# A change to a kernel

A Trainium2 kernel in Tile. Each change is traced through the code before it is run; then its result is given, and at the end why.

## The inputs

From the reference program:

~~~python
D_MODEL = 1024
BATCH = 1
SEQ = 256
DEPTH = 1
N_META = 16
BLOCK_Q = 128
EPS = 1e-6
MLA_HEADS = 8
MLA_Q_RANK = 256
MLA_KV_RANK = 256
MLA_NOPE_DIM = 64
MLA_ROPE_DIM = 32
MLA_V_DIM = 64
MLA_QK_DIM = MLA_NOPE_DIM + MLA_ROPE_DIM
ROPE_THETA = 10000.0
DIFF_HEADS = 4
DIFF_HEAD_DIM = 64
DIFF_V_DIM = 2 * DIFF_HEAD_DIM
DIFF_QK_WIDTH = DIFF_HEADS * 2 * DIFF_HEAD_DIM
DIFF_V_WIDTH = DIFF_HEADS * DIFF_V_DIM
NUM_BUCKETS = 32
MAX_DISTANCE = 128
_S1 = MLA_Q_RANK
_S2 = _S1 + MLA_KV_RANK
_S3 = _S2 + MLA_ROPE_DIM
_S4 = _S3 + DIFF_QK_WIDTH
_S5 = _S4 + DIFF_QK_WIDTH
IN_WIDTH = _S5 + DIFF_V_WIDTH
IN_SPLITS = (_S1, _S2, _S3, _S4, _S5)
MIX_WIDTH = MLA_HEADS * MLA_V_DIM + DIFF_V_WIDTH
PEER_HEADS = 8
PEER_N_KEYS = 128
PEER_N_EXPERTS = PEER_N_KEYS * PEER_N_KEYS
PEER_TOPK = 16
PEER_QUERY_DIM = 256
PEER_SUBKEY_DIM = PEER_QUERY_DIM // 2
PEER_CHUNK = 128
MEM_LEN = 256
HEAD_DIM = 64
CONV_CH = D_MODEL // 4
MOBA_WIDTH = D_MODEL // 2
GLA_WIDTH = D_MODEL // 4
def setup_inputs(seed=0):
    out = dict(first_inputs(seed))
    for name, value in second_inputs(seed + 1).items():
        if name != "x":
            out[name + "_2"] = value
    return out
def setup_inputs(seed=0):
    import zlib
    import numpy as np
    out = dict(_drawn_inputs(seed))
    spreads = {}
    factors = {'mla_q_norm': 5.27,
     'mla_kv_norm': 4.521,
     'mla_qk_norm_q': 5.222,
     'mla_qk_norm_k': 5.171,
     'sc_conv_b_2': 6.914,
     'gla_b_gate_2': 8.0,
     'gla_norm_g_2': 4.787,
     'norm_xattn_g_2': 8.0,
     'norm_mem_g_2': 8.0,
     'ffn_conv_b_2': 27.752,
     'norm_ffn_g_2': 8.0}
    for name, (base, spread) in spreads.items():
        noise = np.random.default_rng([zlib.crc32(name.encode()), seed]).standard_normal(out[name].shape)
        drawn = base * np.exp(spread * noise) if base else spread * noise
        out[name] = __import__('jax').numpy.asarray(drawn.astype(out[name].dtype))
    for name, factor in factors.items():
        out[name] = (out[name] * factor).astype(out[name].dtype)
    return out
~~~

## The kernel

This version passes the check below. Parts that the changes do not touch are left out, as marked.

~~~python
import math
from contextlib import ExitStack
import numpy as np
import concourse.bass as bass
import concourse.tile as tile
from concourse import mybir
F32 = mybir.dt.float32
F32R = mybir.dt.float32r
F16 = mybir.dt.float16
U32 = mybir.dt.uint32
AF = mybir.ActivationFunctionType
OP = mybir.AluOpType
AX = mybir.AxisListType
TABLED = (AF.Exp, AF.Sqrt, AF.Gelu, AF.Silu, AF.Ln)
EPS = 1e-6
P = 128
NM = 16
T = 256
S = NM + T
D = 1024
KD = D // P
NEG = -1e30
FF = 2752
NF = 22
NSLOT = 96
ORDER = "dk dk k k dk k k dk k v k v v dq q q dq q q dq q q dq q q dk dk dk dk q dq dq dq dq"
AREA = {"s1": 16384, "s2": 6656, "s3": 6656}
def _plan():
    g = []
    def add(name, n, first=0):
        g.extend((name, i) for i in range(first, first + n))
    for name, n, first in (("ckv", 2, 0), ("kr", 1, 0), ("cq", 2, 0), ("dk", 2, 0), ("ukn", 1, 0), ("dk", 2, 2),
                           ("uv", 1, 0), ("dq", 1, 0), ("uq", 1, 0), ("dq", 2, 1), ("uq", 1, 1), ("dq", 1, 3),
                           ("dv", 4, 0), ("woa", 4, 0), ("wob", 4, 0), ("wq", 16, 0)):
        add(name, n, first)
    add("u", NSLOT)
    for j in range(0, P - NSLOT, 2):
        add("v", 2, j)
        add("u", 2, NSLOT + j)
    add("v", NSLOT, P - NSLOT)
    for name, n in (("xk", 2), ("glr", 1), ("gk", 1), ("gq", 1), ("mk", 4), ("mq", 4), ("mv", 4), ("gv", 2),
                    ("go", 2), ("cc", 2), ("ch", 2), ("cb", 2), ("wob2", 4), ("woa2", 4), ("xq", 2), ("xv", 2),
                    ("xo", 2)):
        add(name, n)
    for f in range(NF):
        g += [("ua", f), ("ug", f)] + [("dn", f - 1)] * (f > 0)
    g.append(("dn", NF - 1))
    return g
PLAN = _plan()
def _stat(w):
    k, m = w.shape
    b = w.reshape(k // P, P, m // P, P).transpose(2, 0, 1, 3).reshape(-1, 8, P, P)
    return b.transpose(0, 2, 1, 3)
def _mov(w):
    k, n = w.shape
    j = 1024 // n
    return w.reshape(k // (P * j), j, P, n).transpose(0, 2, 1, 3)
_SWAP = np.concatenate([np.arange(16, 32), np.arange(0, 16)])
def _pad_cols(w, n):
    return np.concatenate([w, np.zeros((w.shape[0], n - w.shape[1]), w.dtype)], 1)
def _units(i):
    w = i["w_in"][0]
    uq = i["mla_w_uq"][0].reshape(256, 8, 96)
    ukv = i["mla_w_ukv"][0].reshape(256, 8, 128)
    kr = w[:, 512:544]
    kr = np.concatenate([kr, kr[:, _SWAP]] * 2, 1)
    r = uq[:, :, 64:]
    r = np.concatenate([r, r[:, :, _SWAP]], 2)
    even, odd = np.concatenate([uq[:, :, :64], r], 2), np.concatenate([r, uq[:, :, :64]], 2)
    uq = np.concatenate([(odd if h % 2 else even)[:, h] for h in range(8)], 1)
    wo, wo2 = i["w_out"][0], i["w_out_2"][0]
    wo2 = np.concatenate([wo2[768:], wo2[:256], wo2[256:768]], 0)
    w2 = i["w_in_2"][0]
    kv = i["xattn_wkv_2"][0]
    up = i["ffn_w_up_2"][0]
    dn = i["ffn_w_down_2"][0]
    dn = np.concatenate([dn, np.zeros((NF * P - FF, D), dn.dtype)], 0)
    c = np.ascontiguousarray
    return {
        "dk": _stat(w[:, 1056:1568]), "dq": _stat(w[:, 544:1056]), "dv": np.concatenate([_mov(w[:, 1568:1824]), _mov(w[:, 1824:2080])], 0),
        "ckv": _stat(w[:, 256:512]), "kr": _stat(kr), "cq": _stat(w[:, 0:256]),
        "ukn": _stat(c(ukv[:, :, :64]).reshape(256, 512)), "uv": _mov(c(ukv[:, :, 64:]).reshape(256, 512)),
        "uq": _stat(uq), "woa": _stat(wo[:512]), "wob": _stat(wo[512:]),
        "xk": _stat(kv[:, :256]), "xv": _mov(kv[:, 256:]),
        "wq": _stat(i["peer_w_query"][0]),
        "u": i["peer_u"][0].reshape(P, P, KD, P).transpose(0, 3, 2, 1),
        "v": i["peer_v"][0].reshape(P, P, KD, P),
        "mk": _stat(w2[:, 1280:1792]), "mq": _stat(w2[:, 768:1280]), "mv": _mov(w2[:, 1792:2304]),
        "gq": _stat(w2[:, 2304:2432]), "gk": _stat(w2[:, 2432:2560]), "gv": _mov(w2[:, 2560:2816]),
        "go": _mov(w2[:, 2816:3072]), "glr": _stat(_pad_cols(w2[:, 3072:3088], P)),
        "cb": _stat(w2[:, 0:256]), "cc": _stat(w2[:, 256:512]), "ch": _stat(w2[:, 512:768]),
        "woa2": _stat(wo2[:512]), "wob2": _stat(wo2[512:]), "xq": _stat(i["xattn_wq_2"][0]), "xo": _stat(i["xattn_wo_2"][0]),
        "ua": _stat(_pad_cols(up[:, :FF], NF * P)), "ug": _stat(_pad_cols(up[:, FF:], NF * P)),
        "dn": dn.reshape(NF, P, KD, P),
    }
def _cols(v):
    return np.ascontiguousarray(np.reshape(v, (-1, P)).T)
def _vec_list(i):
    def pad(v):
        return np.concatenate([v, np.zeros(P - v.size, v.dtype)])[:, None]
    def halves(v):
        v = np.asarray(v).reshape(-1, 2, FF)
        z = np.zeros((v.shape[0], 2, NF * P - FF), v.dtype)
        return np.concatenate([_cols(np.concatenate([v, z], 2)[a]) for a in range(v.shape[0])], 1)
    two = lambda v: np.concatenate([v, v])[:, None]
    rope = lambda v: np.concatenate([v[64:], v[64:][_SWAP]] * 2)[:, None]
    rb = np.zeros((P, 4), np.float32)
    rb[:32] = i["rel_bias"]
    wg = np.zeros((P, P), np.float32)
    wg[:16] = i["gla_w_gate_2"][0]
    out = [
        ("attn", _cols(i["attn_norm"][0])), ("ffn", _cols(i["ffn_norm"][0])),
        ("qn", _cols(i["mla_q_norm"][0])), ("kvn", _cols(i["mla_kv_norm"][0])),
        ("gqn", two(i["mla_qk_norm_q"][0][:64])), ("gkn", two(i["mla_qk_norm_k"][0][:64])),
        ("gqr", rope(i["mla_qk_norm_q"][0])), ("gkr", rope(i["mla_qk_norm_k"][0])),
        ("dqn", two(i["diff_q_norm"][0])), ("dkn", two(i["diff_k_norm"][0])),
        ("subln", _cols(i["diff_subln"][0])),
        ("lamq", np.concatenate([pad(i["diff_lambda_q1"][0]), pad(i["diff_lambda_q2"][0])], 1)),
        ("lamk", np.concatenate([pad(i["diff_lambda_k1"][0]), pad(i["diff_lambda_k2"][0])], 1)),
        ("relb", rb), ("mem", _cols(i["norm_mem_g_2"][0])), ("mix", _cols(i["norm_mix_g_2"][0])),
        ("xat", _cols(i["norm_xattn_g_2"][0])), ("ffn2", _cols(i["norm_ffn_g_2"][0])),
        ("fin", _cols(i["final_norm_g_2"])),
        ("scw", np.concatenate([_cols(i["sc_conv_w_2"][0][j]) for j in range(3)], 1)),
        ("scb", _cols(i["sc_conv_b_2"][0])), ("gb", _cols(i["gla_b_gate_2"][0])),
        ("gng", two(i["gla_norm_g_2"][0])), ("wg", wg),
        ("fcw", halves(i["ffn_conv_w_2"][0])), ("fcb", halves(i["ffn_conv_b_2"][0])),
    ]
    return out
VEC = {}
_o = 0
for _n, _w in (("attn", 8), ("ffn", 8), ("qn", 2), ("kvn", 2), ("gqn", 1), ("gkn", 1), ("gqr", 1), ("gkr", 1),
               ("dqn", 1), ("dkn", 1), ("subln", 1), ("lamq", 2), ("lamk", 2), ("relb", 4), ("mem", 8), ("mix", 8),
               ("xat", 8), ("ffn2", 8), ("fin", 8), ("scw", 6), ("scb", 2), ("gb", 1), ("gng", 1), ("wg", P),
               ("fcw", 6 * NF), ("fcb", 2 * NF)):
    VEC[_n] = (_o, _w)
    _o += _w
NVEC = _o
def _bucket(d):
    n = np.maximum(d, 0)
    nf = np.maximum(n, 1).astype(np.float32)
    large = 16 + (np.log(nf / np.float32(16)) / np.float32(math.log(8.0)) * np.float32(16)).astype(np.int32)
    return np.where(n < 16, n, np.minimum(large, 31))
NR = 400
def _consts():
    f = np.float32
    p = np.arange(P)
# ... lines 147 to 149 left out
    c["iota"] = np.tile(p.astype(f), (P, 1))
# ... lines 151 to 169 left out
    e["far"] = np.tile(np.where(d >= 0, 0.0, NEG).astype(f), (P, 1))
# ... lines 171 to 173 left out
CST, EAR = {}, {}
# ... lines 175 to 179 left out
def _feat(x):
    return np.ascontiguousarray(x.T.reshape(KD, P, -1).transpose(1, 0, 2))
# ... lines 182 to 199 left out
    def __init__(self, t, view, box, shape, chain, dt):
        self.t, self.view, self.box, self.shape, self.chain, self.dt = t, view, box, tuple(shape), chain, dt
    def _of(self, view):
        off = view.__array_interface__["data"][0] - self.t.base
        p0, f0 = divmod(off, self.t.free)
        f1 = f0 + 1 + sum((n - 1) * s for n, s in zip(view.shape[1:], view.strides[1:]))
        return (p0, p0 + view.shape[0], f0, f1)
    def __getitem__(self, idx):
        if self.view is not None:
            v = self.view[idx]
            return _Ref(self.t, v, self._of(v), v.shape, self.chain + (("i", idx),), self.dt)
        s = np.broadcast_to(np.zeros(1, np.int8), self.shape)[idx].shape
        return _Ref(self.t, None, self.box, s, self.chain + (("i", idx),), self.dt)
    def bitcast(self, dt):
        return _Ref(self.t, self.view, self.box, self.shape, self.chain + (("b", dt),), dt)
    def to_broadcast(self, shape):
        return _Ref(self.t, None, self.box, shape, self.chain + (("t", tuple(shape)),), self.dt)
    def rearrange(self, pattern, shape, **kw):
        return _Ref(self.t, None, self.box, shape, self.chain + (("r", pattern, kw),), self.dt)
    def via(self, fn, shape):
        return _Ref(self.t, None, self.box, shape, self.chain + (("f", fn),), self.dt)
    def real(self):
        a = self.t.tile
        for c in self.chain:
            if c[0] == "i":
                a = a[c[1]]
            elif c[0] == "b":
                a = a.bitcast(c[1])
            elif c[0] == "f":
                a = c[1](a)
            elif c[0] == "t":
                a = a.to_broadcast(list(c[1]))
            else:
                a = a.rearrange(c[1], **c[2])
        return a
class _Tile(_Ref):
    __slots__ = ("tag", "tile", "uses", "base", "free", "log", "seq", "keep", "name", "last")
    def __init__(self, shape, dt, tag, name):
        keep = np.empty(shape, np.int8)
        self.keep, self.tag, self.name = keep, tag, name
        self.base = keep.__array_interface__["data"][0]
        self.free = int(np.prod(shape[1:]))
        self.tile, self.uses, self.log, self.seq, self.last = None, 0, [], None, None
        _Ref.__init__(self, self, keep, (0, shape[0], 0, self.free), shape, (), dt)
# ... lines 244 to 246 left out
LAG = {"pe": 0.0, "v": 130.0, "s": 143.0, "g": 130.0, "q": 0.0}
class _Engine:
    def __init__(self, flow, name):
        self._flow, self._name = flow, name
    def __getattr__(self, meth):
        return lambda *a, **k: self._flow.op(self._name, meth, a, k)
class Flow:
    def __init__(self, tc, nc):
        self.tc, self.nc = tc, nc
        self.ops, self.tags, self.order = [], {}, {}
        self.bias, self.window, self.psum, self.hold = 0, 60, (), ()
        for n in ("pe", "v", "s", "g", "q"):
            setattr(self, n, _Engine(self, n))
        self.real = {"pe": nc.tensor, "v": nc.vector, "s": nc.scalar, "g": nc.gpsimd, "q": nc.sync}
    def tag(self, tag, pool, bufs):
        self.tags[tag] = (pool, bufs)
        self.order[tag] = []
    def tile(self, shape, dt, tag, name=None):
        t = _Tile(shape, dt, tag, name or tag)
        return t
    def op(self, eng, meth, args, kw):
# ... lines 268 to 276 left out
        ins = [a for a in refs if not any(a is b for b in o.outs)]
        deps = set(h.n for h in self.hold)
        for a in ins:
            self._track(o, a, False, deps)
        for a in o.outs:
            self._track(o, a, True, deps)
# ... lines 283 to 313 left out
        def free(a):
            return int(np.prod(a.shape[1:]))
# ... lines 316 to 358 left out
    def schedule(self):
# ... lines 360 to 384 left out
        def fits(o):
            need = {}
            for t in o.tiles:
                if id(t) not in alive:
                    k = need.get(t.tag, 0)
                    if t.seq != nxt[t.tag] + k or busy[t.tag] + k >= self.tags[t.tag][1]:
                        return False
                    need[t.tag] = k + 1
            return True
        dma_free = 0.0
        while done < len(ops):
            progress = False
            for e in self.real:
                if clock[e] > now or not ready[e]:
# ... lines 399 to 456 left out
                                                    for e, r in ready.items() if r]))
            now = events[0][0]
            while events and events[0][0] <= now:
                _, kind, n = heapq.heappop(events)
                if kind == 0:
                    o = ops[n]
                    done += 1
                    for t in o.tiles:
                        uses[id(t)] -= 1
                        if not uses[id(t)]:
                            busy[t.tag] -= 1
                    for u in users[n]:
                        same = ops[u].eng == o.eng and o.meth != "dma_start"
                        heapq.heappush(events, (now + (LAG[o.eng] if same else 200.0), 1, u))
                elif kind == 1:
                    left[n] -= 1
                    if not left[n]:
                        heapq.heappush(ready[ops[n].eng], (ops[n].prio, n))
        self.span = now
        return result
    def emit(self):
        def real(a):
            return a.real() if isinstance(a, _Ref) else a
        order = self.schedule()
        left = {}
        with self.tc.manual_schedule():
            for o in order:
                for t in o.tiles:
                    if t.tile is None:
                        pool, bufs = self.tags[t.tag]
                        t.tile = pool.tile(list(t.keep.shape), t.dt, name=t.name, tag=t.tag, bufs=bufs)
                f = getattr(self.real[o.eng], o.meth)
                f(*[real(a) for a in o.args], **{k: real(a) for k, a in o.kw.items()})
def build(tc, A, O, stop=None):
    with ExitStack() as ctx:
        _build(tc, tc.nc, ctx, A, O, stop)
def _build(tc, nc, ctx, A, O, stop):
    fl = Flow(tc, nc)
    PE, V, SC, G, Q = fl.pe, fl.v, fl.s, fl.g, fl.q
    def pool(name, **kw):
        return ctx.enter_context(tc.tile_pool(name=name, bufs=1, **kw))
    sb, pp = pool("sb"), pool("pp", space=bass.MemoryType.PSUM)
    dr = pool("dr", space=bass.MemoryType.DRAM)
    for tag, bufs in (("raw", 4), ("wh", 3), ("wl", 3), ("ch", 3), ("cl", 3), ("sm", 20), ("t", 4), ("u", 2), ("hs", 6), ("acc", 2)):
        fl.tag(tag, sb, bufs)
    for tag in ("d", "g", "s", "p"):
        fl.tag(tag, pp, 2)
    fl.psum = ("d", "g", "s", "p")
    fl.tag("dram", dr, 1)
    def one(shape, dt, name):
        fl.tag(name, sb, 1)
        return fl.tile(shape, dt, name)
    vec = one([P, NVEC], F32, "vec")
    cst = one([P, A["cst"].shape[1]], F32, "cst")
    eps = one([P, 2], F32, "eps")
    h1 = one([P, KD, T], F32, "h1")
    ah = one([P, KD, T], F32R, "ah")
    al = one([P, KD, T], F32R, "al")
    for tag in ("s1", "s2", "s3"):
        fl.tag(tag, sb, 1)
    def area(tag, dt=F32):
        t = fl.tile([P, AREA[tag]], dt, tag)
        at = [0]
        def reg(*dims, back=None):
            n = int(np.prod(dims))
            off = at[0] if back is None else back
            assert off + n <= AREA[tag], (tag, off, dims)
            if back is None:
                at[0] += n
            a = t[:, off:off + n]
            return Grid(a, dims) if len(dims) == 2 else a
        reg.at, reg.tile = at, t
        return reg
    class Grid:
        def __init__(self, flat, dims):
            self.flat, self.dims = flat, dims
        def __getitem__(self, idx):
            if not isinstance(idx, tuple):
                idx = (idx,)
            idx = idx + (slice(None),) * (3 - len(idx))
            r, a, b = idx
            n, m = self.dims
            if isinstance(a, int):
                b0, b1, _ = b.indices(m)
                return self.flat[r, a * m + b0:a * m + b1]
            a0, a1, _ = a.indices(n)
            f = self.flat[r, a0 * m:a1 * m]
            f = f.rearrange("p (a b) -> p a b", (f.shape[0], a1 - a0, m), a=a1 - a0)
            return f[:, :, b]
    def v_(name, j=0, n=1, rows=slice(None)):
        o = VEC[name][0] + j
        return vec[rows, o:o + n]
    def c_(name, rows=slice(None)):
        o, n = CST[name]
        return cst[rows, o:o + n]
    ident = c_("ident")
    def sm(n=8):
        return fl.tile([P, 32], F32, "sm")[:, :n]
    def bank(tag, name=None):
        return fl.tile([P, 512], F32, tag, name)
    state = {"i": 0, "by": ("s", "v")}
    def unit(name, hi=None, lo=None):
        hi, lo = hi or state["by"][0], lo or state["by"][1]
        i = state["i"]
        assert PLAN[i][0] == name, (PLAN[i], name)
        state["i"] = i + 1
        raw = fl.tile([P, 8, P], F32, "raw")
        Q.dma_start(raw, A["st"][i])
        wh = fl.tile([P, 8, P], F32R, "wh")
        wl = fl.tile([P, 8, P], F32R, "wl")
        if hi == "s":
            SC.activation(wh, raw, AF.Copy)
        else:
            V.tensor_copy(wh, raw)
        (V if lo == "v" else G).tensor_sub(wl, raw, wh.bitcast(F32))
        return wh, wl
    def mm3(out, lh, ll, rh, rl, start, stop, **kw):
        PE.matmul(out, lh, rh, start=start, stop=False, **kw)
        PE.matmul(out, lh, rl, start=False, stop=False, **kw)
        PE.matmul(out, ll, rh, start=False, stop=stop, **kw)
    def stat8(o, w, xh, xl, cols):
        wh, wl = w
        for k in range(8):
            mm3(o, wh[:, k], wl[:, k], xh[:, k, cols], xl[:, k, cols], k == 0, k == 7)
    def dense(name, xh, xl, cols, n, tag="d"):
        o = bank(tag, name)[:, :n]
        stat8(o, unit(name), xh, xl, cols)
        return o
    def split(src, hi, lo):
        o = SC.activation(hi, src, AF.Copy)
        V.tensor_sub(lo, src, hi.bitcast(F32))
        return o
    def inv_sqrt(out, acc, scale, e):
        o = SC.activation(out, acc, AF.Sqrt, scale=scale, bias=e)
        V.reciprocal(out, out)
        return o
    def mov(w, n):
        return [a.rearrange("p (k a) c -> p k (a c)", (P, 1024 // n, n), k=1024 // n) for a in w]
    TT = [slice(0, P), slice(P, 2 * P)]
    ALL, XS = slice(0, S), slice(NM, S)
    VC = [slice(0, P), slice(NM, NM + P), slice(NM + P, S)]
    E1, E96 = eps[:, 0:1], eps[:, 1:2]
    KT = [(0, NM), (NM, NM + P), (NM + P, S)]
    QT = [(0, P), (P, 2 * P)]
    def square(src, n, scale=1.0):
        q = fl.tile([P, S], F32, "t")[:, :n]
        SC.activation(q, src, AF.Square, scale=scale)
        return q
    def spread(r, c0, cs, toks, wide=False, tag="g"):
        o = bank(tag)
        for c, (lo, hi) in enumerate(toks):
            n, j = hi - lo, c0 + cs * c
            a = r[:n, j:j + P] if wide else r[:n, j:j + 1].to_broadcast([n, P])
            PE.transpose(o[:, lo:hi], a, c_("ident", slice(0, n))[:, :n])
        return o
    def total(o, sqs, vc):
        for c, sl in enumerate(vc):
            for j, q in enumerate(sqs):
                PE.matmul(o[:, c:c + 1], q[:, sl], c_("one"), start=j == 0, stop=j == len(sqs) - 1)
    def squares(x, n, parts, step, early=None):
        acc = None
        for k in range(0, parts, step):
            q = fl.tile([P, 2 * S], F32, "u")[:, :step * n]
            SC.activation(q.rearrange("p (a b) -> p a b", (P, step, n), a=step), x[:, k:k + step], AF.Square)
            if k + step >= parts and early is not None:
                SC.activation(early, q[:, 0:1], AF.Sqrt)
            if acc is not None:
                V.tensor_add(acc, acc, q)
            else:
                acc = q
        return [acc[:, j * n:(j + 1) * n] for j in range(step)]
    def tok_norm(x, rows=True):
        o = bank("g")
        r = sm(8)
        sq = squares(x, T, KD, 2, r[:, 2:3])
        total(o, sq, TT)
        inv_sqrt(r[:, 0:2], o[:, 0:2], 1.0 / D, E1)
        return r, spread(r, 0, 1, QT)[:, :T] if rows else None
    def gained(x, gain, hi, lo):
        SC.activation(hi, x, AF.Copy, scale=gain)
        V.scalar_tensor_tensor(lo, x, gain, hi.bitcast(F32), op0=OP.mult, op1=OP.subtract)
    r1, r2, r3 = area("s1"), area("s2"), area("s3", F32R)
    x = r1(KD, S)
    SC.dma_start(vec[:, 0:8], A["vec"][:, 0:8])
    for k in range(0, KD, 2):
        (SC if k % 4 else Q).dma_start(x[:, k:k + 2], A["xt"][:, k:k + 2])
        if k == 0:
            pre = [unit("ckv", "v")]
    tmp = r2(4416)
    mask = r2(S)
    ear = tmp[:, 0:EAR["mask"][0]]
    def e_(name, rows=slice(None)):
        o, n = EAR[name]
        return ear[rows, o:o + n]
    V.memset(eps[:, 0:1], EPS)
    V.memset(eps[:, 1:2], 96 * EPS)
    nh, nl = r3(KD, S), r3(KD, S)
    ckh, ckl, cqh, cql = r3(2, S), r3(2, S), r3(2, T), r3(2, T)
    mq = r1(8, T, back=0)
    old = r1.at[0]
    mk = r1(8, S)
    dk, dq, dv, mv = r1(4, S), r1(4, T), r1(3, 512), r1(3, 512)
    ckv, cq = r1(2, S), r1(2, T)
    tb, tbr = r1(4, S), Grid(tmp[:, 2944:2944 + 4 * S], (4, S))
    kr, krt, tk, rs = (r1(S) for j in range(4))
    tq = [r1(T) for j in range(2)]
    oo, om = r1(2, 512), r1(2, 512)
    rb, wide = r2(NR), r2(1536)
    for k in range(KD):
        gained(x[:, k], v_("attn", k), nh[:, k], nl[:, k])
    Q.dma_start(vec[:, 8:], A["vec"][:, 8:])
    state["by"] = ("v", "g")
    Q.dma_start(cst, A["cst"])
    pre.append(unit("ckv"))
    Q.dma_start(ear, A["ear"][:, 0:EAR["mask"][0]])
    Q.dma_start(mask, A["ear"][:, EAR["mask"][0]:])
    oc = [bank("d")[:, :S] for j in range(2)]
    for j in range(2):
        stat8(oc[j], pre[j], nh, nl, ALL)
        V.tensor_copy(ckv[:, j], oc[j])
    o = bank("g")
    total(o, squares(x, S, KD, 2), VC)
    r = sm(12)
    rx, em = r[:, 0:3], r[:, 3:6]
    V.tensor_scalar(r[:, 6:9], o[:, 0:3], 1.0 / D, EPS, op0=OP.mult, op1=OP.add)
    V.tensor_scalar(em, r[:, 6:9], EPS, None, op0=OP.mult)
    SC.activation(r[:, 9:12], r[:, 6:9], AF.Sqrt)
    V.reciprocal(rx, r[:, 9:12])
    SC.activation(rs, spread(rx, 0, 1, KT)[:, :S], AF.Copy)
    def inv_rms(acc, m, n, scale, em):
        t = sm(32)[:, :m * n]
        a3, t3 = (a.rearrange("p (c h) -> p c h", (P, m, n), c=m) for a in (acc[:, :m * n], t))
        e3 = em.rearrange("p (c h) -> p c h", (P, m, 1), h=1).to_broadcast([P, m, n])
        V.scalar_tensor_tensor(t3, a3, scale, e3, op0=OP.mult, op1=OP.add)
        SC.activation(t, t, AF.Sqrt)
        V.reciprocal(t, t)
        return t
    def by_head(a, n, m):
        return a.rearrange("p (c f) -> p c f", (P, n, m), c=n)
    V.tensor_scalar(tk, e_("cs"), v_("gkr"), None, op0=OP.mult)
    for half in range(2):
        a, b = slice(64 * half, 64 * half + 64), slice(64 - 64 * half, 128 - 64 * half)
        V.memset(tq[half][a], 1.0)
        V.tensor_scalar(tq[half][b], e_("cs", b)[:, XS], v_("gqr", 0, 1, b), None, op0=OP.mult)
    gd = sm(8)
    V.tensor_mul(gd[:, 0:1], v_("dqn"), v_("dkn"))
    V.tensor_mul(gd[:, 1:2], v_("gqn"), v_("gkn"))
    V.tensor_scalar(gd[:, 2:3], v_("subln"), 0.8, None, op0=OP.mult)
    def latent(x, n, gain, vc, toks, em, hi, lo):
        acc = bank("g")
        total(acc, squares(x, n, 2, 1), vc)
        r = inv_rms(acc, len(vc), 1, 1.0 / 256, em)
        rep = spread(r, 0, 1, toks)
        for j in range(2):
            V.scalar_tensor_tensor(x[:, j], x[:, j], v_(gain, j), rep[:, :n], op0=OP.mult, op1=OP.mult)
            split(x[:, j], hi[:, j], lo[:, j])
    latent(ckv, S, "kvn", VC, KT, em, ckh, ckl)
    V.tensor_mul(krt, dense("kr", nh, nl, ALL, S), rs)
    krs = square(krt, S)
    V.tensor_mul(krt, krt, tk)
    pk = bank("s")[:, :S]
    PE.matmul(pk, e_("fold"), krt, start=True, stop=True)
    SC.activation(kr, pk, AF.Copy)
    pk = bank("p")
    for c, sl in enumerate(VC):
        PE.matmul(pk[:, c:c + 1], krs[:, sl], c_("indk"), start=c == 0, stop=c == 2, skip_group_check=True)
    ek = sm(8)
    V.tensor_scalar(ek[:, 0:3], pk[:, 0:3], 1.0 / 96, EPS, op0=OP.mult, op1=OP.add)
    for j in range(4):
        V.tensor_copy(mk[64:128, 2 * j], kr[64:128])
        V.tensor_copy(mk[0:64, 2 * j + 1], kr[0:64])
    for j in range(2):
        V.tensor_copy(cq[:, j], dense("cq", nh, nl, XS, T))
    latent(cq, T, "qn", TT, QT, em[:, 1:3], cqh, cql)
    pb = bank("s")
    PE.matmul(pb[:4, :NR], v_("relb", 0, 4, slice(0, 32)), e_("hot", slice(0, 32)), start=True, stop=True)
    V.tensor_tensor(rb[:4], pb[:4, :NR], e_("far", slice(0, 4)), op=OP.add)
    drb = fl.tile([4, NR], F32, "dram")
    SC.dma_start(drb, rb[:4])
    SC.dma_start(tbr[:, :], drb.via(lambda a: bass.AP(tensor=a.tensor, offset=a.offset,
                                                      ap=[[1, P], [NR, 4], [1, S]]), (P, 4, S)))
    for j in range(4):
        pf = bank("p")[:, :S]
        PE.matmul(pf, e_("flip"), tbr[:, j], start=True, stop=True)
        SC.activation(tb[:, j], pf, AF.Copy)
    def pair_norm(name, dst, gain, cols, n, vc, toks, em):
        m = 8 * len(vc)
        acc, w = fl.tile([P, 32], F32, "acc"), wide[:, :64 * m]
        a3 = acc[:, :m].rearrange("p (c h) -> p c h", (P, len(vc), 8), c=len(vc))
        for j in range(4):
            b = bank("d", name)
            o = b[:, :n]
            stat8(o, unit(name), nh, nl, cols)
            SC.activation(dst[:, j], o, AF.Copy, scale=gain)
            q = square(o, n)
            for c, sl in enumerate(vc):
                PE.matmul(b[:, 400 + 2 * c:402 + 2 * c], q[:, sl], c_("ind"), start=True, stop=True)
            V.tensor_copy(a3[:, :, 2 * j:2 * j + 2], by_head(b[:, 400:400 + 2 * len(vc)], len(vc), 2))
            yield
        r = inv_rms(acc, len(vc), 8, 1.0 / 64, em)
        V.tensor_copy(w.rearrange("p (a b) -> p a b", (P, m, 64), a=m),
                      r.rearrange("p (a b) -> p a b", (P, m, 1), b=1).to_broadcast([P, m, 64]))
        for j in range(4):
            rep = spread(w, 128 * j, 512, toks, True, "d")
            V.tensor_mul(dst[:, j], dst[:, j], rep[:, :n])
            yield
    def keys():
        wh, wl = unit("ukn")
        acc = bank("g")
        for j in range(4):
            o = bank("d")[:, :S]
            for k in range(2):
                mm3(o, wh[:, 2 * j + k], wl[:, 2 * j + k], ckh[:, k], ckl[:, k], k == 0, k == 1)
            SC.activation(mk[0:64, 2 * j], o[0:64], AF.Copy, scale=gd[0:64, 1:2])
            V.tensor_scalar(mk[64:128, 2 * j + 1], o[64:128], gd[64:128, 1:2], None, op0=OP.mult)
            q = square(o, S)
            for c, sl in enumerate(VC):
                PE.matmul(acc[:, 8 * c + 2 * j:8 * c + 2 * j + 2], q[:, sl], c_("ind"),
                          start=j == 0 and c == 0, stop=j == 3 and c == 2, skip_group_check=True)
            yield
        r = inv_rms(acc, 3, 8, 1.0 / 96, ek[:, 0:3])
        for h in range(8):
            rep = spread(r, h, 8, KT)
            V.tensor_mul(mk[:, h], mk[:, h], rep[:, :S])
            if h % 4 == 3:
                yield
    def values():
        wh, wl = mov(unit("uv"), 512)
        for c in range(3):
            o = bank("d")
            for k in range(2):
                mm3(o, ckh[:, k, VC[c]], ckl[:, k, VC[c]], wh[:, k], wl[:, k], k == 0, k == 1)
            SC.activation(mv[:, c], o, AF.Copy)
            yield
    mr = sm(32)
    def queries():
        acc = bank("g")
        for h in range(8):
            if h % 4 == 0:
                wh, wl = unit("uq")
            o = bank("d")[:, :T]
            for k in range(2):
                mm3(o, wh[:, 2 * (h % 4) + k], wl[:, 2 * (h % 4) + k], cqh[:, k], cql[:, k], k == 0, k == 1)
            V.tensor_mul(mq[:, h], o, tq[h % 2])
            q = square(o, T)
# ... lines 802 to 807 left out
        yield
    parts = {"dk": pair_norm("dk", dk, gd[:, 0:1], ALL, S, VC, KT, em),
             "dq": pair_norm("dq", dq, 0.125, XS, T, TT, QT, em[:, 1:3]), "k": keys(), "v": values(), "q": queries()}
    for name in ORDER.split():
# ... lines 812 to 820 left out
    NB = [NM + P, S]
    def soft(e, s, bias, scale, m, acc):
        V.tensor_tensor_reduce(out=e, in0=s, in1=bias, op0=OP.add, op1=OP.min, scale=scale, scalar=3e38, accum_out=m)
        SC.activation(e, e, AF.Exp, scale=-1.0, bias=m, accum_out=acc)
    def weigh(b, at, n, a0, a1, v, cols, w):
        pts, pms = w[:, 416:800], w[:, 800:1056]
        pt = bank("p")
# ... lines 828 to 831 left out
        PE.transpose(b[:NM, P:2 * P], a1[:, 0:NM], ident)
        SC.activation(pts, pt[:, :3 * P], AF.Copy)
        V.tensor_copy(pms[:NM], b[:NM, :2 * P])
        for c in range(2):
            o = b[:, at + c * n:at + (c + 1) * n]
            PE.matmul(o, pms[:NM, TT[c]], v[:NM, 0, cols], start=True, stop=False)
            for m in range(c + 1):
                PE.matmul(o, pts[:, (c + m) * P:(c + m + 1) * P], v[:, 1 + m, cols], start=False, stop=m == c)
    def mla_head(hd):
        w = tmp[:, 1056 * (hd % 4):1056 * (hd % 4) + 1056]
        s, st = bank("s"), fl.tile([P, 16], F32, "hs")
# ... lines 843 to 855 left out
    def mla_out(j):
        b = bank("g")
        for c in range(2):
            PE.transpose(b[:, TT[c]], om[:, c, P * j:P * j + P], ident)
        split(b[:, :T], ah[:, j], al[:, j])
    ds = sm(32)
    def diff_head(hd):
        w = tmp[:, 1472 * (hd % 3):1472 * (hd % 3) + 1472]
        st = fl.tile([P, 16], F32, "hs")
# ... lines 865 to 903 left out
    def dv_half(n):
        ba, bb = bank("d"), bank("d")
        o = [bb[:, 0:T], ba[:, 0:T], ba[:, T:2 * T]]
        for u in range(2):
            wh, wl = mov(unit("dv"), T)
            for c in range(3):
                for k in range(4):
                    kk = 4 * u + k
                    mm3(o[c], nh[:, kk, VC[c]], nl[:, kk, VC[c]], wh[:, k], wl[:, k], kk == 0 and c < 2,
                        kk == 7 and c != 1, skip_group_check=True)
        for c in range(3):
            SC.activation(dv[:, c, T * n:T * n + T], o[c], AF.Copy, scale=rx[:, c:c + 1])
    state["by"] = ("s", "v")
    for hd in range(8):
# ... lines 918 to 925 left out
    for k in range(0, KD, 4):
        Q.dma_start(h1[:, k:k + 4], A["xt"][:, k:k + 4, XS])
    def half_dense(name, xh, xl, k0):
        for u in range(4):
            wh, wl = unit(name)
            for i in range(2):
                o = bank("d")[:, :T]
                for k in range(4):
                    mm3(o, wh[:, 4 * i + k], wl[:, 4 * i + k], xh[:, k0 + k], xl[:, k0 + k], k == 0, k == 3)
                V.tensor_add(h1[:, 2 * u + i], h1[:, 2 * u + i], o)
    half_dense("woa", ah, al, 0)
    half_dense("wob", ah, al, 4)
    def finish(src):
        for k in range(0, KD, 2):
            Q.dma_start(O["o"][:, k:k + 2], src[:, k:k + 2])
        fl.emit()
# ... lines 942 to 962 left out
    def slots(j, n=1):
        j %= NSLOT
        t, j = (p1, j) if j < 64 else (p3, j - 64) if j < 90 else (p2, j - 90)
        return t.tile[:, j * T:(j + n) * T]
    OH = 6 * T
    ROUTE = one([P, 4, T], F16, "route")
# ... lines 969 to 971 left out
    for g in range(16):
        o = dense("wq", ah, al, slice(0, T), T)
        qt = fl.tile([P, S], F32, "t")[:, :T]
        SC.activation(qt, o, AF.Copy)
        if g % 4 == 0:
            ps_s = [bank("s") for _ in range(2)]
        for c in range(2):
            PE.matmul(ps_s[c][:, (g % 4) * P:(g % 4 + 1) * P], qt[:, TT[c]], skt[:, g], start=True, stop=True)
        if g % 4 == 3:
            for c in range(2):
                SC.activation(s_[c].flat[:, (g - 3) * P:(g + 1) * P], ps_s[c], AF.Copy, scale=rc[:, c:c + 1])
    for k in range(KD):
        split(xn[:, k], ah[:, k], al[:, k])
    def top16(src, val, idx):
        V.max(out=val[:, 0:8], in_=src)
        V.max_index(out=idx[:, 0:8], in_max=val[:, 0:8], in_values=src)
        V.match_replace(out=src, in_to_replace=val[:, 0:8], in_values=src, imm_value=-3.3e38)
        V.max(out=val[:, 8:16], in_=src)
        V.max_index(out=idx[:, 8:16], in_max=val[:, 8:16], in_values=src)
    def four(a, n, b, m, k):
        return a.rearrange("p (a b c) -> p a b c", (P, n, b, m), a=n, b=b)
# ... lines 993 to 1031 left out
        V.reduce_sum(out=z[:, 0:16], in_=wv, axis=AX.X)
# ... lines 1033 to 1047 left out
    def gates(chunk):
        for b in range(NB16):
# ... lines 1050 to 1054 left out
            def row(j, n):
                return ROUTE[:, j:j + 1, ts].to_broadcast([P, n, 16])
# ... lines 1057 to 1062 left out
            for half in range(2):
                o = bank("g")
                for i in range(8):
                    t = 8 * half + i
                    g = o[:, 64 * i:64 * i + 64]
                    PE.matmul(g, o2[:, :, t], hh[:, :, t], start=True, stop=False)
                    PE.matmul(g, o2[:, :, t], hl[:, :, t], start=False, stop=True)
                t0 = 16 * b + 8 * half
                parts = [(0, 64, 0)] if chunk == 0 else [(64, 26, 0), (90, 6, 26), (96, 32, 32)]
# ... lines 1072 to 1077 left out
    def memory():
        o = bank("g")
        for i in range(4):
            m = fl.tile([P, 2 * S], F32, "u")[:, :2 * T].rearrange("p (k c) -> p k c", (P, 2, T), k=2)
# ... lines 1082 to 1092 left out
        rep = fl.tile([P, S], F32, "t")[:, :T]
        SC.activation(rep, spread(r, 0, 1, QT)[:, :T], AF.Copy)
        return r, rep
    hu = {}
    def u_unit(j, lo="v"):
        if j % 2 == 0:
            hu[0] = bank("d")
        o = hu[0][:, (j % 2) * T:(j % 2 + 1) * T]
        stat8(o, unit("u", lo=lo), ah, al, slice(0, T))
        if j % 2 == 1:
            SC.activation(slots(j - 1, 2), hu[0], AF.Gelu)
    acc = []
    def v_unit(j, lo="v"):
        if j == 0:
            acc.extend(bank(tag, "acc") for tag in "sspp")
        a = slots(j)
        ch, cl = fl.tile([P, T], F32R, "ch"), fl.tile([P, T], F32R, "cl")
        split(a, ch, cl)
        wh, wl = unit("v", lo=lo)
        for d in range(8):
            o = acc[d // 2][:, (d % 2) * T:(d % 2 + 1) * T]
            PE.matmul(o, wh[:, d], ch, start=j == 0 and d % 2 == 0, stop=False, skip_group_check=True)
            PE.matmul(o, wh[:, d], cl, start=False, stop=False, skip_group_check=True)
            PE.matmul(o, wl[:, d], ch, start=False, stop=j == P - 1 and d % 2 == 1, skip_group_check=True)
    class Side:
        def __init__(self, gen):
            self.gen, self.left, self.live = gen, 0.0, True
        def step(self, us):
            self.left += us
            while self.live and self.left > 0:
                c = next(self.gen, None)
                if c is None:
                    self.live = False
                else:
                    self.left -= c
        def drain(self):
            self.step(1e9)
# ... lines 1130 to 1159 left out
    r1, r3 = area("s1"), area("s3", F32R)
    xh, xl, xoh, xol = r3(KD, T), r3(KD, T), r3(2, T), r3(2, T)
    tmp = r1(4096)
    mq, mk, mv2 = r1(4, T), r1(4, T), r1(2, 512)
# ... lines 1164 to 1175 left out
    FULL = slice(0, T)
# ... lines 1177 to 1185 left out
    rc, rep = tok_norm(h1)
    SC.activation(rsb, rep, AF.Copy)
    V.memset(ones64, 1.0)
    pair = [None]
# ... lines 1190 to 1196 left out
        SC.activation(w1_, w1_, AF.Exp, scale=-1.0)
        SC.activation(w1_, w1_, AF.Ln, bias=1.0)
        V.scalar_tensor_tensor(la, la, 0.0, w1_, op0=OP.min, op1=OP.subtract)
# ... lines 1200 to 1208 left out
        SC.activation(qd, cs_, AF.Exp, scale=1.0 / 16)
        V.tensor_mul(qd, qd, gq)
        SC.activation(kd, cs_, AF.Exp, scale=-1.0 / 16)
# ... lines 1212 to 1216 left out
    def by_token(name, n, units):
        o = [bank("d")[:, :n] for _ in range(2)]
        j = 1024 // n
        for u in range(units):
            wh, wl = mov(unit(name), n)
            for c in range(2):
                for k in range(j):
                    kk = j * u + k
                    mm3(o[c], ah[:, kk, TT[c]], al[:, kk, TT[c]], wh[:, k], wl[:, k], kk == 0, kk == 7)
        return o
    def gla_scores():
# ... lines 1228 to 1251 left out
    def gla_out():
        p = bank("g")
        for c in range(2):
            for h in range(4):
                PE.matmul(p[:, T * c + 64 * h:T * c + 64 * h + 64], at_[:, 512 * c + P * h:512 * c + P * h + P],
                          gv[:, c, 64 * h:64 * h + 64], start=c == 0 and h == 0, stop=False, skip_group_check=True)
            for n in range(max(1, 2 * c), 2 * c + 2):
                rows = slice(64 * (n % 2), 64 * (n % 2) + 64)
                PE.matmul(p[rows, T * c:T * c + T], qd[:, 64 * n:64 * n + 64], sst[:, n - 1],
                          start=False, stop=n == 3, skip_group_check=True)
        sq = fl.tile([P, 2 * S], F32, "u")[:, :512]
        SC.activation(sq, p, AF.Square)
        z = sm(16)
        V.reduce_sum(out=z[:, 0:8], in_=by_head(sq, 8, 64), axis=AX.X)
        inv_sqrt(z[:, 8:16], z[:, 0:8], 1.0 / 64, E1)
        zb = z[:, 8:16].rearrange("p (c f) -> p c f", (P, 8, 1), f=1).to_broadcast([P, 8, 64])
        V.tensor_tensor(by_head(og.flat, 8, 64), by_head(p, 8, 64), zb, op=OP.mult)
# ... lines 1269 to 1273 left out
        for j in range(2):
            gained(b[:, T * j:T * j + T], v_("gng"), xh[:, j], xl[:, j])
    def conv():
        for j in range(2):
            V.tensor_mul(cc[:, j], dense("cc", ah, al, FULL, T), rsb)
        for j in range(2):
            V.tensor_mul(cu[:, j], dense("ch", ah, al, FULL, T), rsb)
            V.tensor_mul(cu[:, j], cu[:, j], cc[:, j])
            V.tensor_scalar(ca[:, j], cu[:, j], v_("scw", 4 + j), v_("scb", j), op0=OP.mult, op1=OP.add)
            V.scalar_tensor_tensor(ca[:, j, 1:], cu[:, j, :T - 1], v_("scw", 2 + j), ca[:, j, 1:], op0=OP.mult, op1=OP.add)
            V.scalar_tensor_tensor(ca[:, j, 2:], cu[:, j, :T - 2], v_("scw", j), ca[:, j, 2:], op0=OP.mult, op1=OP.add)
        for j in range(2):
            V.tensor_mul(cu[:, j], dense("cb", ah, al, FULL, T), rsb)
            V.tensor_mul(cu[:, j], cu[:, j], ca[:, j])
            split(cu[:, j], xh[:, 2 + j], xl[:, 2 + j])
    def moba_head(hd):
        j, rows = hd // 2, slice(64 * (hd % 2), 64 * (hd % 2) + 64)
        w = tmp[:, 768 * (hd % 4):768 * (hd % 4) + 768]
        pts = w[:, 384:768]
        s, pt, st = bank("s"), bank("p"), fl.tile([P, 16], F32, "hs")
        for q in range(2):
# ... lines 1295 to 1300 left out
            for m in range(q + 1):
                at = P * (q + m)
                PE.transpose(pt[:, at:at + P], e[:, m * P:(m + 1) * P], ident)
        SC.activation(pts, pt[:, :384], AF.Copy)
        if hd % 2 == 0:
            pair[0] = bank("g")[:, :T]
        v = slice(64 * hd, 64 * hd + 64)
        PE.matmul(pair[0][rows], mv2[:, 0, v], pts[:, :T], start=True, stop=False, skip_group_check=True)
        PE.matmul(pair[0][rows, P:], mv2[:, 1, v], pts[:, T:], start=False, stop=True, skip_group_check=True)
    gla_gate()
    gla_keys()
# ... lines 1312 to 1317 left out
    for c in range(2):
        SC.activation(mv2[:, c], o[c], AF.Copy, scale=rc[:, c:c + 1])
    for hd in range(8):
        moba_head(hd)
        if hd % 2:
            split(pair[0], xh[:, 4 + hd // 2], xl[:, 4 + hd // 2])
    o = by_token("gv", 256, 2)
    for c in range(2):
        SC.activation(gv[:, c], o[c], AF.Copy, scale=rc[:, c:c + 1])
    gla_scores()
    o = by_token("go", 256, 2)
# ... lines 1329 to 1331 left out
    conv()
    half_dense("wob2", xh, xl, 4)
    half_dense("woa2", xh, xl, 0)
    if stop == "x1":
        return finish(h1)
    xq = mq
    for k in range(KD):
        gained(h1[:, k], v_("xat", k), ah[:, k], al[:, k])
    rc, _ = tok_norm(h1, False)
    nrc = sm(2)
    V.tensor_scalar(nrc, rc[:, 0:2], -1.0, None, op0=OP.mult)
    for j in range(2):
        SC.activation(xq[:, j], dense("xq", ah, al, FULL, T), AF.Copy, scale=-0.125)
    def xattn_head(hd):
        j, rows = hd // 2, slice(64 * (hd % 2), 64 * (hd % 2) + 64)
        s, pt, st = bank("s"), bank("p"), fl.tile([P, 16], F32, "hs")
# ... lines 1348 to 1359 left out
        pts = w[:, 512:1024]
        SC.activation(pts, pt, AF.Copy)
        if hd % 2 == 0:
            pair[0] = bank("g")[:, :T]
# ... lines 1364 to 1366 left out
    for u in range(2):
        wh, wl = mov(unit("xv"), T)
        for c in range(2):
            for k in range(4):
                kk = 4 * u + k
                mm3(o[c], mh[:, kk, TT[c]], ml[:, kk, TT[c]], wh[:, k], wl[:, k], kk == 0, kk == 7)
    for c in range(2):
        V.tensor_scalar(xv[:, c], o[c], rx[:, c:c + 1], None, op0=OP.mult)
# ... lines 1375 to 1380 left out
    for u in range(2):
        wh, wl = unit("xo")
        for i in range(4):
            o = bank("d")[:, :T]
            for k in range(2):
                mm3(o, wh[:, 2 * i + k], wl[:, 2 * i + k], xoh[:, k], xol[:, k], k == 0, k == 1)
            V.tensor_add(h1[:, 4 * u + i], h1[:, 4 * u + i], o)
    if stop == "x2":
# ... lines 1389 to 1391 left out
    rc, rep = tok_norm(h1)
    SC.activation(rsb, rep, AF.Copy)
    facc = [bank(tag, "facc") for tag in "sspp"]
    def up(name, f, dst, j, tag):
        o = fl.tile([P, S], F32, "t")[:, :T]
        V.tensor_mul(o, dense(name, ah, al, FULL, T, tag), rsb)
        SC.activation(dst, o, AF.Copy, scale=v_("fcw", 4 * NF + j))
        V.scalar_tensor_tensor(dst[:, 1:], o[:, :T - 1], v_("fcw", 2 * NF + j), dst[:, 1:], op0=OP.mult, op1=OP.add)
        V.scalar_tensor_tensor(dst[:, 2:], o[:, :T - 2], v_("fcw", j), dst[:, 2:], op0=OP.mult, op1=OP.add)
    pend = []
    def down(f, ch, cl):
        wh, wl = unit("dn")
        for d in range(8):
            o = facc[d // 2][:, (d % 2) * T:(d % 2 + 1) * T]
            PE.matmul(o, wh[:, d], ch, start=f == 0 and d % 2 == 0, stop=False, skip_group_check=True)
            PE.matmul(o, wh[:, d], cl, start=False, stop=False, skip_group_check=True)
            PE.matmul(o, wl[:, d], ch, start=False, stop=f == NF - 1 and d % 2 == 1, skip_group_check=True)
    for f in range(NF):
        w = tmp[:, 768 * (f % 4):768 * (f % 4) + 768]
# ... lines 1411 to 1414 left out
        SC.activation(sg, fa, AF.Silu, bias=v_("fcb", f))
        V.scalar_tensor_tensor(sg, fg, v_("fcb", NF + f), sg, op0=OP.add, op1=OP.mult)
        ch, cl = fl.tile([P, T], F32R, "ch"), fl.tile([P, T], F32R, "cl")
        last = split(sg, ch, cl)
        if pend:
            down(*pend.pop())
        pend.append((f, ch, cl))
    down(*pend.pop())
    r = sm(8)
    fl.hold = (last,)
    SC.activation(r[:, 2:3], c_("one"), AF.Sqrt)
    fl.hold = ()
    q4 = [r.flat[:, 512 * j:512 * j + 512] for r in (mq, mk) for j in range(2)]
    for i in range(4):
# ... lines 1429 to 1439 left out
    for k in range(KD):
        fl.hold = (root if k > 4 else last,)
        SC.activation(h1[:, k], h1[:, k], AF.Copy, scale=v_("fin", k))
    fl.hold = ()
    for k in range(0, KD, 2):
        V.tensor_tensor(h1[:, k:k + 2], h1[:, k:k + 2], rep, op=OP.mult)
    finish(h1)
_SHAPES = (("st", (len(PLAN), P, 8, P)), ("xt", (P, KD, S)), ("mt", (P, KD, T)), ("sk", (P, 16, P)), ("vec", (P, NVEC)),
           ("cst", (P, sum(n for _, n in CST.values()))), ("ear", (P, sum(n for _, n in EAR.values()))))
def kernel(**inputs):
    import concourse.bacc as bacc
    from concourse.bass_utils import run_bass_kernel_spmd
    arrays = {n: np.ascontiguousarray(a) for n, a in pack({k: np.asarray(v) for k, v in inputs.items()}).items()}
    nc = bacc.Bacc("TRN2", target_bir_lowering=False, num_devices=1)
    ins = {n: nc.dram_tensor(n, s, F32, kind="ExternalInput").ap() for n, s in _SHAPES}
    outs = {"o": nc.dram_tensor("o", (P, KD, T), F32, kind="ExternalOutput").ap()}
    with tile.TileContext(nc) as tc:
        build(tc, ins, outs)
    r = run_bass_kernel_spmd(nc, [arrays], core_ids=[0])
    o = r.results[0]["o"]
    return np.ascontiguousarray(o.transpose(2, 1, 0).reshape(1, T, D))
~~~

## The check

Each version is built for the chip and then run in the instruction-level simulator with its race detector on. The run must end, and the outputs must be finite and agree with the reference within bounds. A version can fail by a data race, a semaphore race, a deadlock, NaN or inf, wrong values, a read of memory that it has not written, or a refusal by the build. The simulator fills memory that was never written with NaN and refuses most reads of bytes that still belong to an earlier tile. Tile gives a tile its slot at its first write; tiles of one tag take their slots in the order in which the code first writes them, while other ready work may be reordered; a deadlock over slots is found when the kernel is built.

## Change 1, to the kernel above

~~~diff
--- before.py
+++ after.py
@@ -23,6 +23,7 @@
 FF = 2752
 NF = 22
 NSLOT = 96
+WARM = 20
 ORDER = "dk dk k k dk k k dk k v k v v dq q q dq q q dq q q dq q q dk dk dk dk q dq dq dq dq"
 AREA = {"s1": 16384, "s2": 6656, "s3": 6656}
 def _plan():
@@ -574,8 +575,15 @@
         PE.matmul(out, lh, rh, start=start, stop=False, **kw)
         PE.matmul(out, lh, rl, start=False, stop=False, **kw)
         PE.matmul(out, ll, rh, start=False, stop=stop, **kw)
-    def stat8(o, w, xh, xl, cols):
+    def stat8(o, w, xh, xl, cols, late=False):
         wh, wl = w
+        if late:
+            for k in range(8):
+                PE.matmul(o, wh[:, k], xh[:, k, cols], start=k == 0, stop=False)
+                PE.matmul(o, wh[:, k], xl[:, k, cols], start=False, stop=False)
+            for k in range(8):
+                PE.matmul(o, wl[:, k], xh[:, k, cols], start=False, stop=k == 7)
+            return
         for k in range(8):
             mm3(o, wh[:, k], wl[:, k], xh[:, k, cols], xl[:, k, cols], k == 0, k == 7)
     def dense(name, xh, xl, cols, n, tag="d"):
@@ -641,7 +649,7 @@
     for k in range(0, KD, 2):
         (SC if k % 4 else Q).dma_start(x[:, k:k + 2], A["xt"][:, k:k + 2])
         if k == 0:
-            pre = [unit("ckv", "v")]
+            pre = [unit("ckv", "v", "g")]
     tmp = r2(4416)
     mask = r2(S)
     ear = tmp[:, 0:EAR["mask"][0]]
@@ -650,6 +658,12 @@
         return ear[rows, o:o + n]
     V.memset(eps[:, 0:1], EPS)
     V.memset(eps[:, 1:2], 96 * EPS)
+    SC.activation(eps[:, 0:1], eps[:, 0:1], AF.Copy)
+    zero = fl.tile([P, T], F32R, "ch")
+    G.memset(zero.bitcast(F32), 0.0)
+    warm = bank("p")[:, :T]
+    for j in range(WARM):
+        PE.matmul(warm, zero[:, :P], zero, start=True, stop=True)
     nh, nl = r3(KD, S), r3(KD, S)
     ckh, ckl, cqh, cql = r3(2, S), r3(2, S), r3(2, T), r3(2, T)
     mq = r1(8, T, back=0)
@@ -672,8 +686,9 @@
     Q.dma_start(mask, A["ear"][:, EAR["mask"][0]:])
     oc = [bank("d")[:, :S] for j in range(2)]
     for j in range(2):
-        stat8(oc[j], pre[j], nh, nl, ALL)
+        stat8(oc[j], pre[j], nh, nl, ALL, True)
         V.tensor_copy(ckv[:, j], oc[j])
+    fl.hold = (PE.matmul(warm[:, 0:1], nh[:, 7, :P], nl[:, 7, 0:1], start=True, stop=True),) if 0 else ()
     o = bank("g")
     total(o, squares(x, S, KD, 2), VC)
     r = sm(12)
~~~

### Trace

1. The hunks in order.
- `WARM = 20`: a new constant, the trip count of the warm-up loop.
- `stat8(..., late=False)`: a new branch that reorders the 24 matmuls of one group into `o`.
- `unit("ckv", "v", "g")`: the `tensor_sub` into `wl` of the first unit moves from VectorE to GpSimd; tags raw, wh, wl.
- Warm-up block: an in-place ScalarE Copy on `eps[:, 0:1]`; a new tile `zero` ([128, 256], F32R, tag "ch"); a GpSimd memset of it through an F32 view; a new PSUM tile `warm` (tag "p"); 20 matmuls.
- `stat8(oc[j], pre[j], nh, nl, ALL, True)`: both ckv groups, tag "d", take the new branch.
- `fl.hold = (...) if 0 else ()`: touches `fl.hold`.

2. Does the late branch form the same sum? The old order per k is wh·xh, wh·xl, wl·xh. The new first loop gives, for k = 0, `start=True` on wh0·xh0 and `start=False` on wh0·xl0; k = 4 and k = 7 have `start=False` on both. The second loop gives wl_k·xh_k for k = 0..7, with `stop=True` at k = 7 only. The count is 16 + 8 = 24, equal to 8 × 3. The group has one start, on the first matmul, and one stop, on the last. The output is `bank("d")[:, :S]`, 272 fp32 = 1088 bytes of a 2 KiB bank. The Trainium skill, page "PSUM — Partial Sum Buffer", states that MATMULs start and complete in program order and that the first-matmul flag clears the written-bits of its bank. `oc[0]` and `oc[1]` are two live tiles in separate banks, and `warm` is a third, so no start clears another group's bits. Only the order of fp32 additions changes.

3. Is `wl` legal and ordered on GpSimd? `G.tensor_sub(wl, raw, wh.bitcast(F32))` has three SBUF operands, so the ban on PSUM for GpSimd is not touched. The reads of `raw` (DMA) and `wh` (`V.tensor_copy`) and the write of `wl` go through `_track` and then Tile's dependency tracking. The write is to `wl` under its own dtype F32R. The second unit, after `state["by"] = ("v", "g")`, takes this path too. `wl[:, k]` is first read in the second loop of step 2, after the write.

4. The Copy on `eps[:, 0:1]`. `V.memset(eps[:, 0:1], EPS)` writes the column, ScalarE reads it and writes 1e-6 back in fp32. A later reader is `inv_sqrt(..., E1)` in `tok_norm`, which now depends on the ScalarE write of the same bytes. The value is unchanged. Neighbours on ScalarE are the `dma_start` calls for `vec` and `x` before it and the `gained` activations after it; none names `eps`.

5. Slots. Tag "ch" has 3 bufs. `zero` is its first tile, written by the memset and last read by matmul 19; the next "ch" tile is in `v_unit`, far later. The shape [128, 256] equals that of the later tiles, so SBUF use does not grow. Tag "p" has 2 bufs. `warm` is first written by matmul 0, ahead of `pk = bank("p")`, and has no reader, so its last use is matmul 19. PSUM stays at 4 tags × 2 = 8 banks. Could the slot never come free? `uses[id(t)] -= 1` counts every op that names the tile, so the 20 writes release it. The lines of `schedule` and `op` that set up these counts are left out.

6. The warm matmuls by hand. Trips j = 0, 10 and 19 are identical: lhsT `zero[:, :P]` is [128, 128], rhs `zero` is [128, 256], out is [128, 256] fp32 = 1 KiB in one bank, `start=True, stop=True`. Every byte read is covered by the memset of the full tile, so no NaN fill is read and the result is 0. The 20 writes come from one engine with the full array, in program order. The next owner of that bank waits on the tile's release. No other engine touches `warm`.

7. The conditional line. Python evaluates `if 0` first and takes `()`, so the `PE.matmul` on `nh[:, 7, :P]` is never traced and `fl.hold` keeps its initial value.

8. Are the new matmul operands legal as float32r? `zero` is declared `F32R` and read by TensorE as F32R on both sides. Its only writer is `G.memset(zero.bitcast(F32), 0.0)`, whose output access has dtype F32. The writers of every other F32R operand in the printed code are as follows. `SC.activation(wh, raw, AF.Copy)` and `V.tensor_copy(wh, raw)` write `wh` as F32R. `tensor_sub(wl, ...)` writes `wl` as F32R. `split` and `gained` write `hi` and `lo` as F32R. `bitcast(F32)` on such tiles appears only on reads, as in `hi.bitcast(F32)`. The whole hi/lo scheme rests on the write to an F32R destination rounding the value, otherwise `raw - wh` would be zero. The Trainium skill, page "DMA: Bandwidth & Descriptors", agrees: a float32r destination is always a cast from float32, so the two are treated as distinct types with a conversion between them. The memset is the first producer that puts unconverted F32 bytes into a tile that a float32r matmul consumes.

9. Following this through. At run time the bytes are 0.0, which is the same in either type, so the simulator would compute zeros. The check builds for the chip first, and a build-time test on the producer of a float32r operand sees the dtype of the writing instruction, not its value. Here that dtype is F32 for both operands of all 20 matmuls. The Trainium skill does not say whether the back end refuses such a producer, so the refusal is not proven by a stated rule. What the code does show is a type mismatch between writer and reader that no printed line removes: no copy or activation into `zero` as F32R lies between the memset and matmul 0.

10. Weighing. Steps 2 to 7 close: the sum is the same, the GpSimd subtraction has legal operands, slots and banks are released, and nothing unwritten is read. No race, deadlock or wrong value was found. The one open item is the F32 memset feeding float32r matmuls. If it is a fault it is met at the build, on every schedule and before any simulation. If the build accepts it, the version runs as before and passes. The forecast is a refusal by the build at the warm-up matmuls, with a pass as the clear alternative.

Verdict before the run: the build refuses it (chance of passing: 42 in 100).

### Result

The version passed the check.

## Why change 1 passed

A near version was refused by the build:

~~~text
AssertionError: memset: ap has dtype dt.float32r, which MEMSET cannot write (the compiler back end fails NEFF generation with NCC_IXCG864, an ISA check); memset a float32 bitcast of the access pattern instead, ap.bitcast(dt.float32), which fills it with the constant's float32 bits (a float32r matmul truncates the low 12 mantissa bits of whatever the tile holds)
  line 493, in build: _build(tc, tc.nc, ctx, A, O, stop)
  line 1461, in _build: finish(h1)
  line 956, in finish: fl.emit()
  line 490, in emit: f(*[real(a) for a in o.args], **{k: real(a) for k, a in o.kw.items()})
~~~

From that version to this one:

~~~diff
--- before.py
+++ after.py
@@ -661,5 +661,5 @@
     SC.activation(eps[:, 0:1], eps[:, 0:1], AF.Copy)
     zero = fl.tile([P, T], F32R, "ch")
-    V.memset(zero, 0.0)
+    G.memset(zero.bitcast(F32), 0.0)
     warm = bank("p")[:, :T]
     for j in range(WARM):
~~~

The riskiest new access is the write of `zero`, a `[P, T]` F32R tile that all 20 warm-up matmuls read on both sides. `G.memset(zero.bitcast(F32), 0.0)` keeps it right: it writes the whole tile, 128 × 256 elements, through a float32 view before matmul 0.

The deciding rule comes from the near version's message: MEMSET cannot write an access pattern of dtype float32r. That version had `V.memset(zero, 0.0)` and the build refused it while `fl.emit()` traced it. The message names the accepted form, `ap.bitcast(dt.float32)`, and says a float32r matmul truncates the low 12 mantissa bits of whatever the tile holds. The value 0.0 is unchanged by that, and nothing reads `warm`.

Two things differ in that line, the engine and the dtype. The message blames the dtype only; a GpSimd memset of the plain F32R tile and a VectorE memset of the bitcast were not run. GpSimd is legal here because `zero` lies in SBUF.

The rest holds by the code: the `late` branch issues 16 + 8 = 24 matmuls with one start and one stop, `warm` and the two `oc` tiles take separate banks, and `if 0 else ()` traces nothing. The pass is a build and a simulator run; the chip was not run.

The trace in hindsight. Steps 8 to 10 went wrong. Step 9 supposed that "a build-time test on the producer of a float32r operand sees the dtype of the writing instruction", and step 10 still forecast the refusal. The dtype test shown by the message runs the other way: it refuses the F32R memset and asks for the bitcast.

Step 8 stretched its source. The Trainium skill, page "DMA: Bandwidth & Descriptors", says that a float32r destination casts, but in a table about DMAs.

The printed code showed no certain fault: steps 2 to 7 closed, step 9 found the bytes to be 0.0 in either type, and the kernel already views F32R tiles through `bitcast(F32)`, a view of the same 4-byte elements. The counts in steps 2, 5 and 6 hold on recount.

To carry over. When a change adds a memset of a float32r tile, check the dtype of the access pattern it writes: the build refuses float32r there and its message asks for a float32 bitcast. A float32 view on that write is therefore no ground to expect a refusal.
